# A change to a kernel

A Trainium2 kernel in raw Bass. Each change is traced through the code before it is run; then its result is given, and at the end why.

## The inputs

From the reference program:

~~~python
D_MODEL = 1024
BATCH = 1
SEQ = 256
DEPTH = 2
HEAD_DIM = 64
H_GDN = (3 * D_MODEL) // (8 * HEAD_DIM)
H_MOBA = D_MODEL // (4 * HEAD_DIM)
H_MLSTM = D_MODEL // HEAD_DIM - H_GDN - H_MOBA
W_GDN = H_GDN * HEAD_DIM
W_MOBA = H_MOBA * HEAD_DIM
W_MLSTM = H_MLSTM * HEAD_DIM
MIX_WIDTH = W_GDN + W_MOBA + W_MLSTM
CONV_WIDTH = 4
GDN_CHUNK = 64
MLSTM_CHUNK = 64
MOBA_BLOCK = 256
MOBA_TOPK = 3
MOBA_Q_BLOCK = 128
D_FF = 2816
N_SUB = 3
ALPHA = (2 * DEPTH) ** 0.25
BETA_INIT = (8 * DEPTH) ** -0.25
ADA_INIT = 0.1
LN_EPS = 1e-5
NORM_EPS = 1e-6
IN_SIZES = [3 * W_GDN, H_GDN, H_GDN, W_GDN,
            3 * W_MOBA,
            2 * W_MLSTM, W_MLSTM, H_MLSTM, H_MLSTM, W_MLSTM]
IN_SPLITS = [int(s) for s in np.cumsum(IN_SIZES)[:-1]]
D_IN = int(sum(IN_SIZES))
N_MEM = 256
DA_HEADS = 4
DA_HEAD_DIM = 64
DA_V_DIM = 2 * DA_HEAD_DIM
DA_WIDTH = DA_HEADS * DA_V_DIM
HG_HEADS = 4
HG_DK = 128
HG_DV = 128
HG_WIDTH = HG_HEADS * HG_DV
HG_CHUNK = 64
HG_MIN_FORGET = 1e-20
def setup_inputs(seed=0):
    out = dict(first_inputs(seed))
    for name, value in second_inputs(seed + 1).items():
        if name != "x":
            out[name + "_2"] = value
    return out
def setup_inputs(seed=0):
    import zlib
    import numpy as np
    out = dict(_drawn_inputs(seed))
    spreads = {}
    factors = {'gdn_norm': 25.454,
     'mlstm_i_bias': 64.0,
     'mlstm_norm': 7.145,
     'da_lambda_2': 3.352,
     'da_norm_g_2': 21.668,
     'hg_lb_fwd_2': 8.0,
     'hg_lb_bwd_2': 23.265,
     'hg_norm_g_2': 29.475,
     'conv_b_2': 6.688,
     'mem_2': 2.938,
     'w_mem_kv_2': 2.975}
    for name, (base, spread) in spreads.items():
        noise = np.random.default_rng([zlib.crc32(name.encode()), seed]).standard_normal(out[name].shape)
        drawn = base * np.exp(spread * noise) if base else spread * noise
        out[name] = __import__('jax').numpy.asarray(drawn.astype(out[name].dtype))
    for name, factor in factors.items():
        out[name] = (out[name] * factor).astype(out[name].dtype)
    return out
~~~

## The kernel

This version passes the check below. Parts that the changes do not touch are left out, as marked.

~~~python
import math
from contextlib import ExitStack
import numpy as np
import concourse.bass as bass
from concourse import mybir
F32 = mybir.dt.float32
F32R = mybir.dt.float32r
I32 = mybir.dt.int32
ALU = mybir.AluOpType
ACT = mybir.ActivationFunctionType
AX = mybir.AxisListType.X
ADD, SUB, MUL, MAX, MIN = ALU.add, ALU.subtract, ALU.mult, ALU.max, ALU.min
D = 1024
T = 256
FF = 2816
NF = FF // 128
ALPHA = 4 ** 0.25
CH = 2048
# ... lines 19 to 24 stand in the diff
        ("ada_b", 144), ("ln_g", 48), ("ln_b", 48), ("lin_g", 8), ("lin_b", 8), ("ln1_g", 16), ("ln1_b", 16),
        ("ln2_g", 16), ("ln2_b", 16), ("gconv", 72), ("mconv", 48), ("cw", 264), ("cb", 88), ("lbf", 8), ("lbb", 8),
# ... lines 27 to 32 left out
def mixer1_cols():
# ... lines 34 to 38 left out
    tm = [r(1152, 1164) + r(3468, 3480)]
# ... lines 40 to 44 left out
    out += [("tm", c) for c in tm[1:]]
    return out
def mixer2_cols():
# ... lines 48 to 53 stand in the diff
    def ffn(l, i):
        a = []
        for m in range(NF // 2):
            a += [("w13", l, i, 0, m), ("w13", l, i, 1, m)]
        return a
    wkv = [("wkv", l, n) for l in range(2) for n in range(4)]
# ... lines 60 to 78 stand in the diff
    return s
def weave(body, extra):
    out, n = [], 0
    for i, b in enumerate(body):
        out.append(b)
        while n < len(extra) * (i + 1) // len(body):
            out.append(extra[n])
            n += 1
    return out
# ... lines 88 to 93 left out
    S = np.zeros((len(SCHED), 128, CH), np.float32)
# ... lines 95 to 150 left out
    rows = []
# ... lines 152 to 158 left out
    cols = np.concatenate(rows, 0).T
    heads = np.zeros((2, 128, 2), np.float32)
# ... lines 161 to 166 left out
    vec = np.concatenate([a.reshape(-1, D) for a in (
        inp["ada_b"].reshape(2, 3, 3, D)[:, :, 2], inp["ln_g"], inp["ln_b"], inp["ln_in_g_2"][None], inp["ln_in_b_2"][None],
        inp["ln1_g_2"], inp["ln1_b_2"], inp["ln2_g_2"], inp["ln2_b_2"])], 0)
# ... lines 170 to 183 left out
VEC = dict(gate=0, ln_g=6, ln_b=12, lin_g=18, lin_b=19, ln1_g=20, ln1_b=22, ln2_g=24, ln2_b=26)
# ... lines 185 to 193 left out
class Queues:
    def __init__(self, nc, ctx):
        self.nc, self.ctx = nc, ctx
        self.sem, self.cnt, self.seen, self.q = {}, {}, {}, {}
        for e in ("pe", "dve", "act", "pool", "sp"):
            self.sem[e] = ctx.enter_context(nc.semaphore("s_" + e))
# ... lines 200 to 202 left out
    def op(self, e, fn, after, inc=True):
# ... lines 204 to 212 left out
    def dma(self, e, sem, out, in_, *after):
        if sem not in self.sem:
            self.sem[sem] = self.ctx.enter_context(self.nc.semaphore("d_" + sem))
            self.cnt[sem] = 0
        self.op(e, lambda g: g.dma_start(out, in_), after, inc=False)
        w, fn, _ = self.q[e][-1]
        self.q[e][-1] = (w, fn, (sem, 16))
        self.cnt[sem] += 16
        return (sem, self.cnt[sem])
    def wait(self, e, *after):
        self.op(e, None, after, inc=False)
    def now(self, *engines):
        return [(e, self.cnt[e]) for e in (engines or ("pe", "dve", "act", "pool")) if self.cnt[e]]
    def play(self, e, eng):
        for w, fn, inc in self.q[e]:
# ... lines 228 to 235 left out
        self.t, self.lo, self.hi, self.dep = t, lo, hi, dep
# ... lines 237 to 241 left out
    def get(self, shape, dt=F32, high=False):
        size = (int(np.prod(shape[1:])) * 4 + 31) // 32 * 32
        fr = sorted(self.free_)
        runs, i = [], 0
        while i < len(fr):
            j = i
            while j + 1 < len(fr) and fr[j + 1][0] == fr[j][1]:
                j += 1
            if fr[j][1] - fr[i][0] >= size:
                runs.append((fr[i][0], fr[j][1]))
            i = j + 1
        assert runs, ("full", shape, [(a, b - a) for a, b, _ in fr])
        lo = runs[-1][1] - size if high else runs[0][0]
        hi = lo + size
        dep, rest = [], []
        for a, b, t in fr:
            if b <= lo or a >= hi:
                rest.append((a, b, t))
                continue
            dep += t
            if a < lo:
                rest.append((a, lo, t))
            if b > hi:
                rest.append((hi, b, t))
        self.free_ = rest
        self.n += 1
        return Buf(self.nc.alloc_sbuf_tensor_at(f"t{self.n}", list(shape), dt, offset=lo), lo, hi, dep)
    def fits(self, shape):
        size = (int(np.prod(shape[1:])) * 4 + 31) // 32 * 32
        end, run = None, 0
        for a, b, _ in sorted(self.free_):
# ... lines 273 to 277 left out
    def put(self, buf, *after):
        self.free_.append((buf.lo, buf.hi, flat(after, [])))
# ... lines 280 to 283 left out
class Prog:
    def __init__(self, nc, ctx, dram):
        self.Q = Queues(nc, ctx)
        self.nc, self.dram = nc, dram
        self.M = Mem(nc, (nc.sbuf_base + 31) // 32 * 32, nc.sbuf_usable_end // 32 * 32)
# ... lines 289 to 294 left out
    def tt(self, e, out, a, b, o, *after):
        return self.Q.op(e, lambda g: g.tensor_tensor(out, a, b, o), after)
    def ts(self, e, out, a, s1, s2, o1, o2, *after):
        if s2 is None:
            return self.Q.op(e, lambda g: g.tensor_scalar(out, a, s1, None, o1), after)
        return self.Q.op(e, lambda g: g.tensor_scalar(out, a, s1, s2, o1, o2), after)
    def stt(self, out, a, s, b, o1, o2, *after):
        return self.Q.op("dve", lambda g: g.scalar_tensor_tensor(out=out, in0=a, scalar=s, in1=b, op0=o1, op1=o2), after)
    def act(self, out, a, f, *after, **k):
        return self.Q.op("act", lambda g: g.activation(out, a, f, **k), after)
# ... lines 305 to 314 left out
    def mm(self, out, l, r, start, stop, *after, inc=False, share=False):
        self.held += 1 + (l.dtype == F32)
        return self.Q.op("pe", lambda g: g.matmul(out, l, r, start=start, stop=stop, skip_group_check=share), after, inc=inc)
    def tr(self, out, a, *after, inc=False):
        self.held += 1
        n = a.shape[0]
        return self.Q.op("pe", lambda g: g.transpose(out, a, self.ident[0:n, 0:n]), after, inc=inc)
    def bank(self):
        i = next(i % 8 for i in range(self.pn, self.pn + 8) if self.pfree[i % 8] is not None)
        self.pn = i + 1
        t = self.pfree[i]
        self.pfree[i] = None
        return i, self.ps[i], t
    def done(self, i, *after):
        assert self.pfree[i] is None
        self.pfree[i] = flat(after, [])
    def mark(self, name):
        self.marks.append((name, self.held))
    def tap(self, name, ap, *after):
        if name in self.dram:
            self.xt_ = [self.xt_, self.Q.dma("sp", "tap", self.dram[name], ap, after, self.Q.now())]
    def start(self, first=0, last=None):
        Q, M = self.Q, self.M
        self.C = M.get([128, NCONST])
        self.COL = M.get([128, NROW])
        self.HD = M.get([128, 4])
        self.CV = M.get([128, 8])
        self.SC = M.get([128, 8])
        self.POS = M.get([128, 2], I32)
        self.X = M.get([128, 2, D])
        self.G = [M.get([128, D]) for _ in range(1)]
        self.ones = M.get([128, 128])
        self.AB = M.get([128, 16])
        self.acc = M.get([128, D])
        self.accfree = self.acct = None
        self.mod = [M.get([128, 3, 8]) for _ in range(2)]
        self.W = [M.get([128, CH]) for _ in range(NW)]
        self.H = [M.get([128, CH], F32R) for _ in range(NH)]
        self.L = [M.get([128, CH], F32R) for _ in range(NH)]
# ... lines 354 to 364 stand in the diff
        self.wfree = [[] for _ in range(NW)]
        self.hfree = [[] for _ in range(NH)]
        self.landed, self.ready, self.where = {}, {}, {}
        self.nd = self.np_ = self.nt = self.nh = self.rel = 0
        self.tasks = []
        self.lows = []
        self.pending = []
        self.gate_t = [[], []]
        self.mod_t = [{}, {}]
        self.tsc = self.act(self.SC[:, :], self.CV[:, :], ACT.Silu, self.tcv)
        for _ in range(NW):
# ... lines 376 to 384 left out
    def prepare(self):
# ... lines 386 to 394 left out
        else:
# ... lines 396 to 400 left out
            def low():
                t2 = self.tt("dve", self.L[h][:, 0:sz], self.W[w][:, 0:sz], self.H[h][:, 0:sz], SUB, t1)
                self.wfree[w] = [t1, t2]
                self.ready[n] = [t1, t2]
                self.load()
            self.lows.append(low)
            return
        self.load()
    def low(self):
# ... lines 410 to 418 stand in the diff
            self.nt += 1
        n = self.nt
        assert self.S[n] == what, (self.S[n], what)
# ... lines 422 to 427 left out
    def ahead(self, n, k):
        want = n
        while k and want + 1 < len(self.S):
            want += 1
            if self.S[want][0] != "ada":
                k -= 1
        while self.np_ <= min(want, len(self.S) - 1):
            if self.S[self.np_][0] != "ada" and self.nh - self.rel >= NH:
                assert self.np_ > n
                break
            self.prepare()
# ... lines 439 to 441 left out
    def beside(self, n=1):
        idle = 0
        while n and self.tasks and idle < len(self.tasks):
            g = self.tasks.pop(0)
            had = list(self.M.free_)
            r = next(g, "end")
            if r == "end":
                idle = 0
                continue
            self.tasks.append(g)
            if r == "wait":
                idle = idle + 1 if had == self.M.free_ else 0
            else:
# ... lines 455 to 460 stand in the diff
    def room(self, shape, dt=F32, **k):
# ... lines 462 to 475 stand in the diff
        Wv = rr(W[:, :], "p (k n) -> p k n", k=2)
        t = None
# ... lines 478 to 485 stand in the diff
        self.acct = t
        self.wfree[n % NW] = [t]
# ... lines 488 to 490 left out
        def columns():
# ... lines 492 to 502 left out
        def spread():
            xs = []
            for i in range(2):
                b, P, f = self.bank()
                s = slice(i * 512, i * 512 + 512)
                u = self.mm(P[:, :], self.ones[:, :], A[:, s], True, True, t, f, self.tones, inc=True)
                x = self.tt("dve", self.G[0][:, s], P[:, :], self.G[0][:, s], ADD, u, self.tgb)
                self.done(b, x)
# ... lines 511 to 517 stand in the diff
    def up(self, h, H, L, rd, xh, xl, xt, n, cb):
        Hv = rr(H[:, 0:8 * n], "p (k n) -> p k n", k=8)
        Lv = rr(L[:, 0:8 * n], "p (k n) -> p k n", k=8)
        for m in range(n // 128):
            b, P, f = self.bank()
            w = [rd, f]
            for k in range(8):
                w = [w, xt[k]]
                o = slice(m * 128, m * 128 + 128)
                self.mm(P[:, 0:T], Hv[:, k, o], xh[:, k, :], k == 0, False, w)
                self.mm(P[:, 0:T], Hv[:, k, o], xl[:, k, :], False, False)
                t = self.mm(P[:, 0:T], Lv[:, k, o], xh[:, k, :], False, k == 7, inc=k == 7)
                w = []
# ... lines 531 to 539 stand in the diff
        Lv = rr(L[:, 0:8 * n], "p (k n) -> p k n", k=8)
        for a in range(2):
            b, P, f = self.bank()
            w = [rd, f]
            for k in range(8):
                w = [w, xt[k]]
                o = slice(a * 128, a * 128 + 128)
                self.mm(P[:, 0:n], xh[:, k, o], Hv[:, k, :], k == 0, False, w)
                self.mm(P[:, 0:n], xh[:, k, o], Lv[:, k, :], False, False)
                t = self.mm(P[:, 0:n], xl[:, k, o], Hv[:, k, :], False, k == 7, inc=k == 7)
                w = []
# ... lines 551 to 586 stand in the diff
            t.append(self.Q.op("dve", lambda g, i=i: g.bn_stats(st[:, a, 4 + 6 * i:10 + 6 * i], r[:, a, i * 512:i * 512 + 512]), after))
# ... lines 588 to 604 stand in the diff
        w = self.abfree
        if mod is None:
            t1 = self.cp("dve", A, g, self.tc2, w)
            t2 = self.cp("dve", B, b, self.tc2, w)
            return [t1, t2]
        p, l, j = mod
        m = self.mod[p]
        tm = [v for k, v in self.mod_t[p].items()]
        t1 = self.tt("dve", A, g, m[:, 1, :], MUL, tm, self.tc2, w)
        t2 = self.tt("dve", B, b, m[:, 1, :], MUL, tm, self.tc2, w)
# ... lines 615 to 683 stand in the diff
        hh = M.get([128, NF, T], F32R)
        hl = M.get([128, NF, T], F32R)
        sa = M.get([128, 4, T])
        hf = M.get([128, 2, T])
        ht = {}
        sfree = [sa.dep] * 4
        hfr = [hf.dep] * 2
        late = []
# ... lines 692 to 694 left out
        for m in range(NF // 2):
# ... lines 696 to 701 left out
            def on_b(k, P, t):
# ... lines 703 to 707 left out
                def split():
                    t2 = self.cp("act", hh[:, f, :], hf[:, u, :], t1, hh.dep)
                    t3 = self.tt("dve", hl[:, f, :], hf[:, u, :], hh[:, f, :], SUB, t2, hl.dep)
# ... lines 711 to 714 left out
            h, H, L, rd = self.take(("w13", l, i, 0, m))
            self.up(h, H, L, rd, self.XH, self.XL, xt, 256, on_a)
            h, H, L, rd = self.take(("w13", l, i, 1, m))
            t = self.up(h, H, L, rd, self.XH, self.XL, xt, 256, on_b)
        flush()
# ... lines 720 to 730 stand in the diff
        hl = M.get([128, NF, T], F32R)
        ya = M.get([128, 4, T])
        yb = M.get([128, 2, T])
        hf = M.get([128, 2, T])
        ht = {}
        afree, bfree, hfr = [ya.dep] * 4, [yb.dep] * 2, [hf.dep] * 2
        late = []
# ... lines 738 to 747 left out
        for m in range(NF // 2):
# ... lines 749 to 757 left out
            def on_b(k, P, t):
# ... lines 759 to 764 left out
                def split():
                    t3 = self.cp("act", hh[:, f, :], hf[:, u, :], t2, hh.dep)
# ... lines 767 to 771 left out
            h, H, L, rd = self.take(("wup", l, 0, m))
            self.up(h, H, L, rd, self.XH, self.XL, xt, 256, on_a)
            h, H, L, rd = self.take(("wup", l, 1, m))
            t = self.up(h, H, L, rd, self.XH, self.XL, xt, 256, on_b)
        flush()
# ... lines 777 to 787 stand in the diff
        self.gate_bias(l, 1)
        cols = mixer1_cols()
        gt = M.get([128, 2, 128])
# ... lines 791 to 798 left out
        t1 = self.mset("pool", vx[:, :, :, :], 1.0, vx.dep)
        tg = {}
# ... lines 801 to 825 left out
        tm, mix, rows = {}, [], []
        late = []
# ... lines 828 to 844 left out
        for n, (kind, c) in enumerate(cols):
# ... lines 846 to 852 left out
            else:
# ... lines 854 to 870 left out
                te = self.tokmajor(h, H, L, rd, self.XH, self.XL, xt, w, tmcb)
        M.put(self.XH, te)
        M.put(self.XL, te)
        self.mark("mix.tasks")
# ... lines 875 to 888 stand in the diff
        mk = lambda s: M.get(s)
        RT, RB, RC, DC = mk([128, 2, 2, 128]), mk([128, T]), mk([128, T]), mk([128, 4])
        self.PSEL = mk([128, 9, 128])
# ... lines 892 to 894 left out
        A, B, y, e, gl, G, Mx, ir, dd = (mk([128, T + 1]) for _ in range(9))
        for t in (RB, RC, DC, A, B, y, Mx, ir):
            z.append(self.mset("pool", t[:, :], 0.0, t.dep))
        b, P, f = self.bank()
# ... lines 899 to 939 left out
        o.append(self.act(B[q1, w], Mx[q1, 1:T + 1], ACT.Exp, tM, scale=-1.0))
        t = self.act(y[q2, w], G[q0, w], ACT.Exp, tG)
        o.append(self.tt("dve", B[q2, w], y[q2, w], A[q2, w], MUL, t, tb))
        g4 = G[q1, w][:, 63:T:64]
# ... lines 944 to 950 stand in the diff
                t = self.tr(P[:, (2 * i + a) * 128:(2 * i + a) * 128 + 128], S[:, a * 128:a * 128 + 128], o, f, inc=i + a == 2)
        trt = self.cp("act", rr(RT[:, :, :, :], "p i a c -> p (i a c)"), P[:, :], t, RT.dep)
        self.done(b, trt)
        for x in (A, B, y, e, gl, G, Mx, ir, dd):
# ... lines 955 to 1004 left out
        tmp = yield from self.room([128, T])
        tf = tmp.dep
# ... lines 1007 to 1019 left out
        Q, M = self.Q, self.M
# ... lines 1021 to 1023 left out
        tn = []
# ... lines 1025 to 1157 left out
        ts_ = self.mset("pool", S2[:, :, :], 0.0, S2.dep)
# ... lines 1159 to 1197 left out
        mh, ml = mix
        sq = yield from self.room([128, 2, 384])
        ms = yield from self.room([128, 4, 6])
        tf = []
# ... lines 1202 to 1213 left out
        Q, M = self.Q, self.M
        S = yield from self.room([128, 4, 384])
# ... lines 1216 to 1246 left out
        mh, ml = mix
# ... lines 1248 to 1261 left out
    def mlstm(self, l, cq, tq, vx, so, ready, rows, mix, tm):
        Q, M = self.Q, self.M
# ... lines 1264 to 1276 left out
        b, P, f = self.bank()
# ... lines 1278 to 1286 left out
        ks = yield from self.room([128, 2, 384])
# ... lines 1288 to 1295 left out
        ts_ = self.mset("pool", Cx[:, :, :], 0.0, Cx.dep)
        tn = []
# ... lines 1298 to 1326 left out
        tf = []
        while not mix:
            yield "wait"
        mh, ml = mix
        for a in range(2):
# ... lines 1332 to 1345 left out
            tf.append(self.tt("dve", h6(hc[:, a, :]), h6(hc[:, a, :]), bc(s[:, a, 6, :], 64), MUL, t))
            yield
# ... lines 1348 to 1354 stand in the diff
        qs = M.get([128, 4, T])
        K2 = M.get([128, 2, 4, T])
# ... lines 1357 to 1362 left out
        R = {}
# ... lines 1364 to 1391 left out
        tmx, mix = {}, []
# ... lines 1393 to 1409 left out
        for n in range(18):
            h, H, L, rd = self.take(("win2", l, n))
# ... lines 1412 to 1418 left out
        while not M.fits([128, 12, T]):
            assert self.beside(), M.free_
        mh = M.get([128, 12, T], F32R, high=True)
        while not M.fits([128, 12, T]):
# ... lines 1423 to 1440 stand in the diff
        M.put(mf, t1, t2)
        xt = [[t1, t2]] * 8
        self.mkv = []
        for l in range(2):
# ... lines 1445 to 1447 left out
            for n in range(4):
                h, H, L, rd = self.take(("wkv", l, n))
# ... lines 1450 to 1460 left out
            ts_ = [Q.dma("pool", f"kv{l}", self.dram["kv"][l, :, 1024 * i:1024 * i + 1024], rr(b[:, :, :], "p k t -> p (k t)"), o)
# ... lines 1462 to 1470 left out
        Q, M = self.Q, self.M
# ... lines 1472 to 1485 left out
    def hg_levels(self, l, lb, qs, K2, B2, tq, tf, R):
        Q, M = self.Q, self.M
        lo = 2.0 ** -63
        E = M.get([128, 2, 4, T])
# ... lines 1490 to 1511 left out
        A = M.get([128, 8, 128])
# ... lines 1513 to 1533 left out
        todo.append(lambda t=t: meet(KL[1], qs, self.ident, [t, tq], 1))
# ... lines 1535 to 1564 left out
        Q, M = self.Q, self.M
        A, ta, tk, tb, E = R["attn"]
# ... lines 1567 to 1596 left out
        for _ in range(6):
# ... lines 1598 to 1623 left out
        tf = []
        while not mix:
            yield "wait"
        mh, ml = mix
# ... lines 1628 to 1660 left out
    def rotary(self):
        Q, M = self.Q, self.M
        self.CS = M.get([128, 2, 2, 8])
        z = M.get([128, 2, 4, 8])
        p = M.get([128, 2])
        t = self.cp("dve", p[:, :], self.POS[:, :], self.tpos, p.dep)
        out = []
        c1 = 6.28125
        c2 = float(np.float32(np.round((2 * math.pi - c1) * 2 ** 20) / 2 ** 20))
        c3 = 2 * math.pi - c1 - c2
        big = 1.5 * 2 ** 23
        for a in range(2):
            x, k, r, y = (z[:, a, i, :] for i in range(4))
            t1 = self.ts("dve", x, self.freq, p[:, a:a + 1], None, MUL, None, t, self.tc, z.dep)
            t2 = self.ts("dve", k, x, 1 / (2 * math.pi), None, MUL, None, t1)
            t2 = self.ts("dve", k, k, big, None, ADD, None, t2)
            t2 = self.ts("dve", k, k, -big, None, ADD, None, t2)
            t2 = self.stt(r, k, -c1, x, MUL, ADD, t2)
            t2 = self.stt(r, k, -c2, r, MUL, ADD, t2)
            t2 = self.stt(r, k, -c3, r, MUL, ADD, t2)
            t2 = self.ts("dve", r, r, 3.1415925, -3.1415925, MIN, MAX, t2)
            out.append(self.act(self.CS[:, 1, a, :], r, ACT.Sin, t2, self.CS.dep))
            t3 = self.ts("dve", y, r, -1.0, None, MUL, None, t2)
            t3 = self.tt("dve", y, y, r, MAX, t3)
            t3 = self.ts("dve", y, y, -1.0, math.pi / 2, MUL, ADD, t3)
            out.append(self.act(self.CS[:, 0, a, :], y, ACT.Sin, t3, self.CS.dep))
        M.put(z, out)
        M.put(p, out)
        self.tcs = out
# ... lines 1690 to 1696 left out
        Q, M = self.Q, self.M
# ... lines 1698 to 1707 left out
        tm = yield from self.room([128, 2, 4, 16, 8])
# ... lines 1709 to 1773 left out
        tf = []
        while not mix:
            yield "wait"
        mh, ml = mix
# ... lines 1778 to 1790 left out
    def memory(self, l, xq, tx, mix, tmx):
        Q, M = self.Q, self.M
# ... lines 1793 to 1798 left out
        mh, ml = mix
# ... lines 1800 to 1833 left out
        back.pop(0)()
        for x in (pp, mx, pT, xq, mk, mv):
# ... lines 1836 to 1847 stand in the diff
        out = []
        for f in range(8):
# ... lines 1850 to 1853 left out
            t3 = self.tt("dve", self.XL[:, f, :], tmp[:, s, :], self.XH[:, f, :], SUB, t2, t1, self.XL.dep)
            tf[s] = t3
            out.append([t1, t3])
        self.mod_t[p] = {"free": out}
# ... lines 1858 to 1884 stand in the diff
        g, b = ROW[n + "_g"] + 8 * i, ROW[n + "_b"] + 8 * i
# ... lines 1886 to 1915 stand in the diff
        Q.wait("sp", t)
def build(nc, dram, keep=None):
    ctx = ExitStack()
    with ctx:
# ... lines 1920 to 1928 left out
        def _(e):
            p.Q.play("sp", e)
        @block.tensor
        def _(e):
            p.Q.play("pe", e)
        @block.vector
        def _(e):
# ... lines 1936 to 1942 left out
def kernel(**inputs):
# ... lines 1944 to 1950 left out
    dram = {k[3:]: nc.dram_tensor(k, v.shape, _mybir.dt.from_np(v.dtype), kind="ExternalInput").ap() for k, v in arrays.items()}
    out = nc.dram_tensor("out_0", (2, 128, D), F32, kind="ExternalOutput").ap()
    dram["out"] = out
    dram["kv"] = nc.dram_tensor("kv", (2, 128, 2048), F32, kind="Internal").ap()
# ... lines 1955 to 1957 left out
~~~

## The check

Each version is built for the chip and then run in the instruction-level simulator with its race detector on. The run must end, and the outputs must be finite and agree with the reference within bounds. A version can fail by a data race, a semaphore race, a deadlock, NaN or inf, wrong values, a read of memory that it has not written, or a refusal by the build. The simulator fills memory that was never written with NaN and refuses most reads of bytes that still belong to an earlier tile.

## Change 1, to the kernel above

~~~diff
--- before.py
+++ after.py
@@ -19,6 +19,8 @@
 NW = 4
 NH = 3
 NEG = -1e30
+GATE_PAUSE = 5
+STEPS = 1
 def row_index():
     at, n = {}, 0
     for name, rows in (
@@ -48,6 +50,8 @@
     r = lambda a, b: list(range(a, b))
     order = [1536, 2048, 2560, 3072, 3584, 0, 512, 1024, 4096]
     return [r(o + h, o + h + 256) for o in order for h in (0, 256)]
+ADA = {(0, 0): [(0, 1), (0, 2)], (0, 1): [], (0, 2): [(1, 0), (1, 1)], (1, 0): [(1, 2)], (1, 1): [], (1, 2): []}
+WOUT2 = [2, 3, 4, 5, 0, 1]
 def schedule():
     s = []
     ada = lambda l, j, v: [("ada", l, j, v, q) for q in range(4)]
@@ -60,19 +64,19 @@
     s += weave(ada(0, 0, 0) + ada(0, 0, 1), wkv)
     for l in range(2):
         for j in range(3):
-            nxt = (l, j + 1) if j < 2 else (l + 1, 0)
-            late = ada(*nxt, 0) + ada(*nxt, 1) if nxt[0] < 2 else []
-            gate = ada(l, j, 2)
+            extra = ada(l, j, 2)
+            for nl, nj in ADA[l, j]:
+                extra += ada(nl, nj, 0) + ada(nl, nj, 1)
             if j == 1:
                 body = [("win", l, n) for n in range(len(mixer1_cols()))]
-                tail = [("wout", l, k) for k in range(4)]
-                s += weave(body, gate + late) + tail
+                s += weave(body, extra) + [("wout", l, k) for k in range(4)]
             else:
-                s += weave(ffn(l, j // 2), gate + late)
-                s += [("w2", l, j // 2, k) for k in range(NF // 2)]
+                w2 = [("w2", l, j // 2, k) for k in range(NF // 2)]
+                n = len(extra) * 2 // 3
+                s += weave(ffn(l, j // 2), extra[:n]) + weave(w2[:8], extra[n:]) + w2[8:]
     for l in range(2):
         s += [("win2", l, n) for n in range(18)]
-        s += [("wout2", l, k) for k in range(6)]
+        s += [("wout2", l, k) for k in WOUT2]
         for m in range(NF // 2):
             s += [("wup", l, 0, m), ("wup", l, 1, m)]
         s += [("wdn", l, k) for k in range(NF // 2)]
@@ -354,11 +358,16 @@
         const = lambda k: self.C[:, CW[k][0]:CW[k][0] + CW[k][1]]
         self.ident, self.neg, self.causal, self.lvl, self.both = (const(k) for k in ("ident", "neg", "causal", "lvl", "both"))
         self.ones64, self.rmask, self.freq, self.sgn, self.mhalf = (const(k) for k in ("ones64", "rmask", "freq", "sgn", "mhalf"))
-        self.tc = Q.dma("act", "c", self.C[:, :], self.dram["cst"])
+        self.tcv = Q.dma("act", "cv", self.CV[:, :], self.dram["c"])
+        self.memf = M.get([128, 8, T])
+        self.xf = M.get([128, 8, T])
+        self.tmf = Q.dma("act", "mem", self.memf[:, :, :], self.dram["memT"])
         self.tc2 = Q.dma("act", "c2", self.COL[:, :], self.dram["cols"])
-        self.th = Q.dma("act", "h", self.HD[:, :], self.dram["heads"])
-        self.tcv = Q.dma("act", "cv", self.CV[:, :], self.dram["c"])
-        self.tpos = Q.dma("act", "pos", self.POS[:, :], self.dram["pos"])
+        self.txf = Q.dma("act", "xf", self.xf[:, :, :], self.dram["xT"])
+        self.tc = Q.dma("pool", "c", self.C[:, :], self.dram["cst"])
+        self.th = Q.dma("pool", "h", self.HD[:, :], self.dram["heads"])
+        self.tpos = Q.dma("pool", "pos", self.POS[:, :], self.dram["pos"])
+        self.xt_ = [Q.dma("pool", "x", self.X[:, a, :], self.dram["x"][a]) for a in range(2)][-1:]
         self.tones = self.mset("pool", self.ones[:, :], 1.0)
         self.S = SCHED[first:last]
         self.first = first
@@ -410,9 +419,7 @@
         while self.lows:
             self.lows.pop(0)()
     def take(self, what):
-        pend, self.pending = self.pending, []
-        for f in pend:
-            f()
+        self.settle(2)
         while self.S[self.nt][0] == "ada":
             while self.np_ <= self.nt:
                 self.prepare()
@@ -455,6 +462,17 @@
                 idle = 0
                 n -= 1
         return idle == 0
+    def need(self, made):
+        def of(k):
+            while k not in made:
+                assert self.beside()
+            return made[k]
+        return of
+    def once(self, first, fin):
+        def run(banks):
+            first()
+            return fin(banks)
+        return run
     def finish_tasks(self):
         while self.tasks:
             assert self.beside() or not self.tasks, ([(g.gi_code.co_name, g.gi_yieldfrom.gi_frame.f_lineno) for g in self.tasks], [(a, b - a) for a, b, _ in sorted(self.M.free_)])
@@ -462,14 +480,19 @@
         while not self.M.fits(shape):
             yield "wait"
         return self.M.get(shape, dt, **k)
+    def settle(self, age=0):
+        pend, self.pending = self.pending, []
+        for n, f in pend:
+            if n + 1 >= age:
+                f()
+            else:
+                self.pending.append((n + 1, f))
     def flush(self):
         while self.nt < len(self.S) and self.S[self.nt][0] == "ada":
             while self.np_ <= self.nt:
                 self.prepare()
             self.nt += 1
-        pend, self.pending = self.pending, []
-        for f in pend:
-            f()
+        self.settle()
     def ada_chunk(self, n, c, W):
         _, l, j, v, q = c
         A = self.acc
@@ -478,8 +501,7 @@
         for i in range(2):
             k = 2 * q + i
             if k == 0:
-                while self.pending:
-                    self.pending.pop(0)()
+                self.settle()
                 t = self.ts("dve", A[:, :], Wv[:, i, :], self.SC[:, 0:1], None, MUL, None, self.landed[n], self.tsc, self.accfree)
             else:
                 t = self.stt(A[:, :], Wv[:, i, :], self.SC[:, k:k + 1], A[:, :], MUL, ADD, t or self.acct, self.landed[n])
@@ -511,7 +533,7 @@
                 xs.append(self.ts("dve", self.G[0][:, s], self.G[0][:, s], 1.0, 0.5 if j != 1 else 1.0, ADD, MUL, x))
             self.gate_t[0] = xs
             self.accfree = [u]
-        self.pending.append(columns if v < 2 else spread)
+        self.pending.append((0, columns if v < 2 else spread))
     def gate_bias(self, l, j):
         self.tgb = self.Q.dma("pool", "gb", self.G[0][:, :], self.dram["vec"][VEC["gate"] + l * 3 + j:VEC["gate"] + l * 3 + j + 1, :].to_broadcast([128, D]),
                               self.gate_free)
@@ -531,9 +553,9 @@
             self.done(b, cb(m, P, t))
             self.low()
             if m < n // 128 - 1:
-                self.beside()
+                self.beside(STEPS)
         self.release(h, t)
-        self.beside()
+        self.beside(STEPS)
         return t
     def tokmajor(self, h, H, L, rd, xh, xl, xt, n, cb):
         Hv = rr(H[:, 0:8 * n], "p (k n) -> p k n", k=8)
@@ -551,36 +573,46 @@
             self.done(b, cb(a, P, t))
             self.low()
             if a == 0:
-                self.beside()
+                self.beside(STEPS)
         self.release(h, t)
-        self.beside()
+        self.beside(STEPS)
         return t
-    def down(self, keys, nk, hh, hl, ht):
-        B = [self.bank() for _ in range(4)]
-        w = {i: B[i][2] for i in range(4)}
-        last = max(0, len(keys) - NH)
+    def down(self, keys, ks, hh, hl, ht, fin, tail=NH):
+        B = [list(self.bank()) for _ in range(4)]
+        last = max(0, len(keys) - tail)
         groups = [[c] for c in range(last)] + [list(range(last, len(keys)))]
+        k0, k1 = ks[0], ks[-1]
         for group in groups:
             got = [self.take(keys[c]) for c in group]
             for a in range(2):
-                for c, (h, H, L, rd) in zip(group, got):
+                for i, (c, (h, H, L, rd)) in enumerate(zip(group, got)):
                     Hv = rr(H[:, :], "p (k n) -> p k n", k=2)
                     Lv = rr(L[:, :], "p (k n) -> p k n", k=2)
                     for kk in range(2):
-                        k = 2 * c + kk
+                        k = ks[2 * c + kk]
                         xh, xl = hh[:, k, a * 128:a * 128 + 128], hl[:, k, a * 128:a * 128 + 128]
                         for n in range(2):
                             P = B[2 * a + n][1]
                             s = slice(n * 512, n * 512 + 512)
-                            self.mm(P[:, :], xh, Hv[:, kk, s], k == 0, False, rd, ht(k), w[2 * a + n])
+                            self.mm(P[:, :], xh, Hv[:, kk, s], k == k0, False, rd, ht(k), B[2 * a + n][2] if k == k0 else None)
                             self.mm(P[:, :], xh, Lv[:, kk, s], False, False)
-                            t = self.mm(P[:, :], xl, Hv[:, kk, s], False, k == nk - 1, inc=(k == nk - 1) or (kk == 1 and n == 1))
-                            if k == nk - 1:
-                                w[2 * a + n] = t
+                            t = self.mm(P[:, :], xl, Hv[:, kk, s], False, k == k1, inc=(k == k1) or (kk == 1 and n == 1))
+                            if k == k1:
+                                B[2 * a + n][2] = t
                     if a == 1:
                         self.release(h, t)
+                        if len(group) > 1 and i < len(group) - 1:
+                            self.ahead(self.np_ - 1, 1)
+                            self.low()
+                    if len(group) > 1 and a == 1 and i == len(group) - 2:
+                        next(fin)
+                if len(group) > 1 and a == 0:
+                    fin = fin(B)
+                    next(fin)
                 self.low()
-        return [(B[i][0], B[i][1], w[i]) for i in range(4)]
+        for out in fin:
+            pass
+        return out
     def stats(self, r, st, a, *after):
         t = []
         for i in range(2):
@@ -588,17 +620,6 @@
         t = self.Q.op("dve", lambda g: g.bn_aggr(st[:, a, 0:2], st[:, a, 4:16]), t)
         t = self.ts("pool", st[:, a, 2:3], st[:, a, 1:2], 1e-5, None, ADD, None, t)
         return self.tt("pool", st[:, a, 3:4], st[:, a, 2:3], self.mhalf[:, 0:1], ALU.pow, t, self.tc)
-    def norm(self, r, st, a, tr, g, b, tgb, fast=False):
-        if a == 0:
-            t = self.ts("dve", r[:, a, :], r[:, a, :], st[:, a, 0:1], st[:, a, 3:4], SUB, MUL, tr)
-        else:
-            t = self.ts("dve", st[:, a, 2:3], st[:, a, 0:1], st[:, a, 3:4], -1.0, MUL, MUL, tr)
-            t = self.act(r[:, a, :], r[:, a, :], ACT.Identity, t, scale=st[:, a, 3:4], bias=st[:, a, 2:3])
-        def affine():
-            e = "dve" if fast else "pool"
-            t1 = self.tt(e, self.X[:, a, :], r[:, a, :], g, MUL, t, tgb, self.xfree)
-            return self.tt(e, self.X[:, a, :], self.X[:, a, :], b, ADD, t1)
-        return t, affine
     def fold(self, cols):
         A, B = self.AB[:, 0:8], self.AB[:, 8:16]
         g, b, mod = cols
@@ -615,69 +636,90 @@
         t2 = self.tt("dve", B, B, m[:, 0, :], ADD, t2)
         self.mod_t[p] = {"free": [t1, t2]}
         return [t1, t2]
-    def to_cols(self, r, tr, tab):
-        tmp = self.M.get([128, 2, T])
-        self.XH = self.M.get([128, 8, T], F32R, high=True)
-        self.XL = self.M.get([128, 8, T], F32R, high=True)
-        tf = [tmp.dep, tmp.dep]
-        out = []
-        for f in range(8):
+    def to_cols(self, r, a, tr, tab, out):
+        tmp, XH, XL = self.tmp, self.XH, self.XL
+        c = slice(a * 128, a * 128 + 128)
+        for f in range(0, 8, 2):
             b, P, fr = self.bank()
+            for i in range(2):
+                u = self.tr(P[:, i * 128:i * 128 + 128], r[:, a, (f + i) * 128:(f + i) * 128 + 128], tr, fr, self.tc, inc=i == 1)
+            s = f // 2 % 2
+            t1, t2 = [], []
+            for i in range(2):
+                A, B = self.AB[:, f + i:f + i + 1], self.AB[:, 8 + f + i:9 + f + i]
+                p = P[:, i * 128:i * 128 + 128]
+                t1.append(self.act(XH[:, f + i, c], p, ACT.Identity, u, tab, XH.dep, scale=A, bias=B))
+                t2.append(self.ts("dve", tmp[:, s, i, :], p, A, B, MUL, ADD, u, tab, tmp.dep if f < 4 and a == 0 else self.tmpf[s]))
+            t3 = self.tt("dve", XL[:, f:f + 2, c], tmp[:, s, :, :], XH[:, f:f + 2, c], SUB, t2, t1, XL.dep)
+            self.tmpf[s] = t3
+            self.done(b, t1, t2)
+            for i in range(2):
+                out[f + i] += [t1, t3]
+    def half_norm(self, R, src, st, a, ts_, dep):
+        t1 = self.ts("dve", st[:, a, 2:3], st[:, a, 0:1], st[:, a, 3:4], -1.0, MUL, MUL, ts_)
+        t1 = self.act(R[:, a, 0:512], src[:, a, 0:512], ACT.Identity, t1, dep, scale=st[:, a, 3:4], bias=st[:, a, 2:3])
+        t2 = self.ts("dve", R[:, a, 512:D], src[:, a, 512:D], st[:, a, 0:1], st[:, a, 3:4], SUB, MUL, ts_, dep)
+        return [t1, t2]
+    def post(self, gate, rows, cols, again=None):
+        Q, M = self.Q, self.M
+        def run(banks):
+            self.settle()
+            self.mark("post")
+            R = M.get([128, 2, D])
+            n_gb = 4 if again else 2
+            GB = M.get([128, n_gb, D])
+            st = M.get([128, 2, 16])
+            rws = rows + (again or [])
+            tg = [Q.dma("pool", "lg", GB[:, i, :], self.dram["vec"][r:r + 1, :].to_broadcast([128, D]), GB.dep, Q.now("dve")) for i, r in enumerate(rws)]
+            out = [[] for _ in range(8)]
+            if cols is not None:
+                tab = self.fold(cols)
+                self.tmp = M.get([128, 2, 2, 128])
+                self.tmpf = [None, None]
+                self.XH = M.get([128, 8, T], F32R, high=True)
+                self.XL = M.get([128, 8, T], F32R, high=True)
+            X, xt, free = self.X, [], []
             for a in range(2):
-                u = self.tr(P[:, a * 128:a * 128 + 128], r[:, a, f * 128:f * 128 + 128], tr[a], fr, self.tc, inc=a == 1)
-            s = f % 2
-            A, B = self.AB[:, f:f + 1], self.AB[:, 8 + f:9 + f]
-            t1 = self.act(self.XH[:, f, :], P[:, 0:T], ACT.Identity, u, tab, self.XH.dep, scale=A, bias=B)
-            t2 = self.ts("dve", tmp[:, s, :], P[:, 0:T], A, B, MUL, ADD, u, tab, tf[s], t1)
-            t3 = self.tt("dve", self.XL[:, f, :], tmp[:, s, :], self.XH[:, f, :], SUB, t2, t1, self.XL.dep)
-            tf[s] = t3
-            self.done(b, t1, t2)
-            out.append([t1, t3])
-        self.abfree = out
-        self.M.put(tmp, out)
-        return out
-    def post(self, banks, gate, rows, cols, last=False):
-        self.mark("post")
-        Q, M = self.Q, self.M
-        R = M.get([128, 2, D])
-        GB = M.get([128, 2, D])
-        st = M.get([128, 2, 16])
-        tg = [Q.dma("pool", "lg", GB[:, i, :], self.dram["vec"][rows[i]:rows[i] + 1, :].to_broadcast([128, D]), GB.dep, Q.now("dve")) for i in range(2)]
-        ts_ = []
-        for i, (b, P, t) in enumerate(banks):
-            a, n = divmod(i, 2)
-            s = slice(n * 512, n * 512 + 512)
-            if gate:
-                t = self.tt("dve", R[:, a, s], P[:, :], self.G[0][:, s], MUL, t, self.gate_t[0], R.dep)
-                self.done(b, t)
-                t = self.stt(R[:, a, s], self.X[:, a, s], ALPHA, R[:, a, s], MUL, ADD, t, self.xt_)
-            else:
-                t = self.stt(R[:, a, s], self.X[:, a, s], ALPHA, P[:, :], MUL, ADD, t, self.xt_, R.dep)
-                self.done(b, t)
-            ts_.append(t)
-            if n == 1:
+                ts_ = []
+                for n in range(2):
+                    b, P, t = banks[2 * a + n]
+                    s = slice(n * 512, n * 512 + 512)
+                    if gate:
+                        t = self.tt("dve", R[:, a, s], P[:, :], self.G[0][:, s], MUL, t, self.gate_t[0], R.dep)
+                        self.done(b, t)
+                        t = self.stt(R[:, a, s], X[:, a, s], ALPHA, R[:, a, s], MUL, ADD, t, self.xt_)
+                    else:
+                        t = self.stt(R[:, a, s], X[:, a, s], ALPHA, P[:, :], MUL, ADD, t, self.xt_, R.dep)
+                        self.done(b, t)
+                    ts_.append(t)
                 ts_.append(self.stats(R, st, a, ts_, st.dep))
+                free += ts_
+                tn = self.half_norm(R, R, st, a, ts_, None)
+                e = "dve" if again or cols is None else "pool"
+                t = self.tt(e, X[:, a, :], R[:, a, :], GB[:, 0, :], MUL, tn, tg)
+                t = self.tt(e, X[:, a, :], X[:, a, :], GB[:, 1, :], ADD, t)
+                if again:
+                    ts_ = self.stats(X, st, a, t, tn)
+                    tn = self.half_norm(R, X, st, a, ts_, t)
+                    t = self.tt("pool", X[:, a, :], R[:, a, :], GB[:, 2, :], MUL, tn, tg)
+                    t = self.tt("pool", X[:, a, :], X[:, a, :], GB[:, 3, :], ADD, t)
+                xt.append(t)
                 if a == 0:
-                    self.ahead(self.np_ - 1, 1)
-                    self.low()
-        self.gate_free = ts_
-        self.xfree = ts_
-        tn, tx = [], []
-        if cols is not None:
-            tab = self.fold(cols)
-        for a in range(2):
-            t1, t2 = self.norm(R, st, a, ts_, GB[:, 0, :], GB[:, 1, :], tg, fast=cols is None)
-            tn.append(t1)
-            tx.append(t2)
-        self.xt_ = [f() for f in tx]
-        out = None
-        if cols is not None:
-            out = self.to_cols(R, tn, tab)
-        M.put(R, Q.now())
-        M.put(GB, Q.now())
-        M.put(st, Q.now())
-        return out
-    def ffn1(self, l, i, xt):
+                    yield
+                if cols is not None:
+                    self.to_cols(R, a, tn, tab, out)
+                if a == 0:
+                    yield
+            self.gate_free = free
+            self.xt_ = xt
+            if cols is not None:
+                self.abfree = out
+                M.put(self.tmp, out)
+            for b in (R, GB, st):
+                M.put(b, Q.now())
+            yield out
+        return run
+    def ffn1(self, l, i, xt, fin):
         self.mark("ffn1")
         M = self.M
         self.gate_bias(l, 2 * i)
@@ -720,11 +762,11 @@
         M.put(self.XH, t)
         M.put(self.XL, t)
         self.mark("w2")
-        banks = self.down([("w2", l, i, k) for k in range(NF // 2)], NF, hh, hl, lambda k: ht[k])
+        out = self.down([("w2", l, i, k) for k in range(NF // 2)], range(NF), hh, hl, lambda k: ht[k], fin)
         for b in (hh, hl, sa, hf):
             M.put(b, self.Q.now())
-        return banks
-    def ffn2(self, l, xt):
+        return out
+    def ffn2(self, l, xt, fin):
         self.mark("ffn2")
         M = self.M
         hh = M.get([128, NF, T], F32R)
@@ -777,11 +819,11 @@
         M.put(self.XH, t)
         M.put(self.XL, t)
         self.mark("wdn")
-        banks = self.down([("wdn", l, k) for k in range(NF // 2)], NF, hh, hl, lambda k: ht[k])
+        out = self.down([("wdn", l, k) for k in range(NF // 2)], range(NF), hh, hl, lambda k: ht[k], fin)
         for b in (hh, hl, ya, yb, hf):
             M.put(b, self.Q.now())
-        return banks
-    def mixer1(self, l, xt):
+        return out
+    def mixer1(self, l, xt, fin):
         self.mark("mixer1")
         Q, M = self.Q, self.M
         COL = self.COL
@@ -875,14 +917,17 @@
         mh = M.get([128, 8, T], F32R, high=True)
         ml = M.get([128, 8, T], F32R, high=True)
         mix += [mh, ml]
-        self.finish_tasks()
-        for b in (*rows[0][:4], gt, self.PSEL):
-            M.put(b, Q.now())
+        while 1 not in tm:
+            assert self.beside()
         self.mark("mix.wout")
-        banks = self.down([("wout", l, k) for k in range(4)], 8, mh, ml, lambda k: tm[k])
+        def end():
+            self.finish_tasks()
+            for b in (*rows[0][:4], gt, self.PSEL):
+                M.put(b, Q.now())
+        out = self.down([("wout", l, k) for k in range(4)], range(8), mh, ml, self.need(tm), self.once(end, fin), 2)
         M.put(mh, Q.now("pe"))
         M.put(ml, Q.now("pe"))
-        return banks
+        return out
     def gate_rows(self, l, gt, tg):
         Q, M = self.Q, self.M
         z = []
@@ -944,7 +989,8 @@
         t = self.tt("dve", ir[q1, 0:4], g4, Mx[q1, 0:T:64], ADD, r, o)
         t = self.tt("dve", ir[q1, 4:8], ir[q1, 0:4], Mx[q1, 64:T + 1:64], SUB, t)
         tdc = self.act(DC[q1, :], ir[q1, 4:8], ACT.Exp, t)
-        yield
+        for _ in range(GATE_PAUSE):
+            yield
         b, P, f = self.bank()
         for i, S in enumerate((A, B)):
             for a in range(2):
@@ -1348,7 +1394,7 @@
         yield from self.to_mix(hc, tf, 5, lambda i: self.COL[:, ROW["mnorm"] + 3 * l + i:ROW["mnorm"] + 3 * l + i + 1], mh, ml, tm, 3)
         for b in (nd, hc, sq, s, so):
             M.put(b, Q.now())
-    def mixer2(self, l, xt):
+    def mixer2(self, l, xt, fin):
         self.mark("mixer2")
         Q, M = self.Q, self.M
         XH, XL = self.XH, self.XL
@@ -1423,18 +1469,19 @@
             assert self.beside(), M.free_
         mix += [mh, M.get([128, 12, T], F32R, high=True)]
         mh, ml = mix
-        self.finish_tasks()
+        while 5 not in tmx:
+            assert self.beside()
         self.mark("wout2")
-        banks = self.down([("wout2", l, k) for k in range(6)], 12, mh, ml, lambda k: tmx[k])
+        ks = [2 * k + i for k in WOUT2 for i in range(2)]
+        out = self.down([("wout2", l, k) for k in WOUT2], ks, mh, ml, self.need(tmx), self.once(self.finish_tasks, fin), 2)
         M.put(mh, Q.now("pe"))
         M.put(ml, Q.now("pe"))
-        return banks
+        return out
     def memory_kv(self):
         Q, M = self.Q, self.M
-        mf = M.get([128, 8, T])
+        mf, t = self.memf, self.tmf
         eh = M.get([128, 8, T], F32R)
         el = M.get([128, 8, T], F32R)
-        t = Q.dma("act", "mem", mf[:, :, :], self.dram["memT"], mf.dep)
         fl = lambda b: rr(b[:, :, :], "p k t -> p (k t)")
         t1 = self.cp("act", fl(eh), fl(mf), t, eh.dep)
         t2 = self.tt("dve", fl(el), fl(mf), fl(eh), SUB, t1, el.dep)
@@ -1836,12 +1883,10 @@
             M.put(x, Q.now())
     def first_input(self, p, l, j):
         Q, M = self.Q, self.M
-        xf = M.get([128, 8, T])
+        xf, tx = self.xf, self.txf
         tmp = M.get([128, 2, T])
         self.XH = M.get([128, 8, T], F32R, high=True)
         self.XL = M.get([128, 8, T], F32R, high=True)
-        tx = Q.dma("act", "xf", xf[:, :, :], self.dram["xT"], xf.dep)
-        self.xt_ = [Q.dma("act", "x", self.X[:, a, :], self.dram["x"][a]) for a in range(2)][-1:]
         tm = [v for k, v in self.mod_t[p].items() if k != "free"]
         A, B = self.mod[p][:, 1, :], self.mod[p][:, 0, :]
         tf = [tmp.dep] * 2
@@ -1858,27 +1903,6 @@
         M.put(xf, out)
         M.put(tmp, out)
         return out
-    def renorm(self, cols):
-        self.mark("renorm")
-        Q, M = self.Q, self.M
-        R = M.get([128, 2, D])
-        GB = M.get([128, 2, D])
-        st = M.get([128, 2, 16])
-        v = VEC["lin_g"]
-        tg = [Q.dma("pool", "lg", GB[:, i, :], self.dram["vec"][v + i:v + i + 1, :].to_broadcast([128, D]), GB.dep) for i in range(2)]
-        tab = self.fold(cols)
-        tn, tx = [], []
-        for a in range(2):
-            ts_ = self.stats(self.X, st, a, self.xt_, st.dep)
-            t = self.ts("dve", R[:, a, :], self.X[:, a, :], st[:, a, 0:1], st[:, a, 3:4], SUB, MUL, ts_, R.dep)
-            t1 = self.tt("pool", self.X[:, a, :], R[:, a, :], GB[:, 0, :], MUL, t, tg)
-            tx.append(self.tt("pool", self.X[:, a, :], self.X[:, a, :], GB[:, 1, :], ADD, t1))
-            tn.append(t)
-        self.xt_ = tx
-        out = self.to_cols(R, tn, tab)
-        for b in (R, GB, st):
-            M.put(b, Q.now())
-        return out
     def rowsof(self, n, i):
         return [VEC[n + "_g"] + i, VEC[n + "_b"] + i]
     def colsof(self, n, i):
@@ -1886,30 +1910,26 @@
         return self.COL[:, g:g + 8], self.COL[:, b:b + 8]
     def run(self, until=None):
         Q = self.Q
-        self.gate_free = self.xfree = self.abfree = None
+        self.gate_free = self.abfree = None
         self.start()
         self.memory_kv()
         self.flush()
         xt = self.first_input(0, 0, 0)
+        self.rotary()
         for l in range(2):
-            banks = self.ffn1(l, 0, xt)
-            xt = self.post(banks, True, self.rowsof("ln", 3 * l), (*self.colsof("ln", 3 * l), ((3 * l + 1) % 2, l, 1)))
+            xt = self.ffn1(l, 0, xt, self.post(True, self.rowsof("ln", 3 * l), (*self.colsof("ln", 3 * l), ((3 * l + 1) % 2, l, 1))))
             self.tap(f"x{3 * l}", self.X[:, :, :], self.xt_)
-            banks = self.mixer1(l, xt)
-            xt = self.post(banks, True, self.rowsof("ln", 3 * l + 1), (*self.colsof("ln", 3 * l + 1), ((3 * l + 2) % 2, l, 2)))
+            xt = self.mixer1(l, xt, self.post(True, self.rowsof("ln", 3 * l + 1), (*self.colsof("ln", 3 * l + 1), ((3 * l + 2) % 2, l, 2))))
             self.tap(f"x{3 * l + 1}", self.X[:, :, :], self.xt_)
-            banks = self.ffn1(l, 1, xt)
-            cols = (*self.colsof("ln", 3 * l + 2), (1, 1, 0)) if l == 0 else None
-            xt = self.post(banks, True, self.rowsof("ln", 3 * l + 2), cols)
-            self.tap(f"x{3 * l + 2}", self.X[:, :, :], self.xt_)
-        self.rotary()
-        xt = self.renorm((*self.colsof("lin", 0), None))
+            if l == 0:
+                fin = self.post(True, self.rowsof("ln", 2), (*self.colsof("ln", 2), (1, 1, 0)))
+            else:
+                fin = self.post(True, self.rowsof("ln", 5), (*self.colsof("lin", 0), None), self.rowsof("lin", 0))
+            xt = self.ffn1(l, 1, xt, fin)
         for l in range(2):
-            banks = self.mixer2(l, xt)
-            xt = self.post(banks, False, self.rowsof("ln1", l), (*self.colsof("ln1", l), None))
+            xt = self.mixer2(l, xt, self.post(False, self.rowsof("ln1", l), (*self.colsof("ln1", l), None)))
             self.tap(f"y{2 * l}", self.X[:, :, :], self.xt_)
-            banks = self.ffn2(l, xt)
-            xt = self.post(banks, False, self.rowsof("ln2", l), (*self.colsof("ln2", l), None) if l == 0 else None, last=l == 1)
+            xt = self.ffn2(l, xt, self.post(False, self.rowsof("ln2", l), (*self.colsof("ln2", l), None) if l == 0 else None))
             self.tap(f"y{2 * l + 1}", self.X[:, :, :], self.xt_)
         for a in range(2):
             t = Q.dma("sp", "out", self.dram["out"][a], self.X[:, a, :], self.xt_)
~~~

### Trace

1. Hunks in order.
- `GATE_PAUSE`, `STEPS`, `ADA`, `WOUT2`: new constants.
- `schedule`: ada chunks placed by `ADA`, a third woven into `w2[:8]`; `wout2` reordered.
- `start`: `memf`, `xf` allocated; DMAs on semaphores `c`, `h`, `pos`, `x` move to pool.
- `take`, `settle`, `flush`, `ada_chunk`: `pending` holds `(age, f)`.
- `need`, `once`: new helpers.
- `up`, `tokmajor`: `beside(STEPS)`.
- `down`: takes `ks`, `fin`, `tail`; four banks; drives `fin`.
- `norm` and `renorm` removed.
- `to_cols`: per half `a`, one bank per pair of `f`; `tmp`, `XH`, `XL`.
- `half_norm`, `post`: generator; `R`, `GB`, `st`, semaphore `lg`.
- `ffn1`, `ffn2`, `mixer1`, `mixer2`: pass `fin`.
- `gate_rows`: five yields.
- `memory_kv`, `first_input`, `run`: moved loads; `rotary` earlier.

2. `to_cols`, first trip, `a = 0`, `f = 0`. Two transposes write `P[:, 0:128]` and `P[:, 128:256]` of one bank, and `u` is the token of the second. Then, for `i` in 0 and 1:
- `t1.append(self.act(XH[:, f + i, c], p, ACT.Identity, u, tab, XH.dep, ...))`
- `t2.append(self.ts("dve", tmp[:, s, i, :], p, A, B, MUL, ADD, u, tab, tmp.dep if f < 4 and a == 0 else self.tmpf[s]))`

Both read `p`, 128 partitions, so all four quadrants of that bank.

3. Does anything keep the ScalarE read apart from the VectorE read? The removed line was `self.ts("dve", tmp[:, s, :], P[:, 0:T], A, B, MUL, ADD, u, tab, tf[s], t1)`, ending in `t1`. The new `ts` does not name `t1`. Its waits are these:
- `u` is a pe token.
- `tab` is the pair of dve tokens from `fold`.
- `tmp.dep` holds tokens issued before the allocation, so before these activations.
- `self.tmpf[s]` is `t3` from two trips earlier. At `a = 0`, `f = 4` it is `t3` of `f = 0`, which covers activations on an earlier bank only. At the last trip, `a = 1`, `f = 6`, it is `t3` of `f = 2`.

The activations wait on `u`, `tab` and `XH.dep`, none of which is this trip's `t2`. The first VectorE wait on `t1` is in `t3`, issued after both `ts` reads. When `u` fires, both engines may read the bank at once.

4. Is a read against a read a fault? The Trainium skill, page "PSUM — Partial Sum Buffer", states that two engines on one bank and quadrant at once raise `PSUM_COLLISION`. ScalarE read against VectorE read is included, whether the columns are the same or disjoint, and colliding readers mostly get wrong data. Its rule is to guard by bank and quadrant with semaphores. This kernel places its own waits through `Queues.op`. The body of `op` is left out; its printed arguments are the engine, the function, `after` and `inc`. The conflict stands on all 8 trips of every `post` that has `cols`, first at the end of `ffn1(0, 0, ...)`.

5. What runs before that point?
- `start`: the moved DMAs carry no cast, and each keeps its own semaphore. The two `x` DMAs share one, and `[-1:]` keeps the token at 32, the full count.
- `memf` and `xf` are 8 KiB per partition each and are fresh. `memory_kv` waits on `self.tmf`, and `first_input` takes `tx = self.txf`.
- `rotary`: it waits on `self.tpos`, `self.tc`, `p.dep`, `z.dep` and `self.CS.dep`. `CS`, 128 bytes, is now held throughout.
- Space: `R`, `GB`, `XH` and `XL` (8 KiB each, but `GB` 16 KiB with `again`) are now taken while `hh` and `hl` (22 KiB each) are held, after the old `XH` and `XL` are put back. `NCONST` and `NROW` are left out, so the total cannot be formed.

6. Does reordering the ada chunks clobber `self.mod`? It has two buffers.
- `ADA[0, 0]` computes both (0, 1) and (0, 2) in the first `ffn1`. `extra` has 4 + 8 + 8 = 20 chunks and `n = 13`. Chunks 0 to 12 are woven into the w13 part, and chunks 13 to 19 into `w2[:8]`.
- `run` reads parity 1 for (0, 1) and parity 0 for (0, 2). Parity 0 was last read in `first_input`, which sets `"free"`, so the two can coexist.
- For (0, 2): (1, 0) uses parity 1 and (1, 1) uses 4 % 2 = 0, both already folded.
- For (1, 0): (1, 2) uses parity 1, folded in the preceding `post`.

Parities alternate without overlap. `columns` is left out. `tm = [v for k, v in self.mod_t[p].items()]` collects what was written, and `self.settle()` opens `run`.

7. `down` for `w2`, 11 keys, `tail = 3`, so `last = 8`. Groups are `[0]` to `[7]`, then `[8, 9, 10]`.
- The last woven chunk follows `w2[7]` and is consumed by the take of key 8.
- With `a = 0`, `k` runs 16 to 21. At `k1 = 21` both `B[0][2]` and `B[1][2]` get incrementing tokens.
- `fin = fin(B)` and `next(fin)` run half 0 up to the first `yield`.
- At `a = 1`, `i = 1`, `next(fin)` runs `to_cols` for half 0. It uses banks other than `B[2]` and `B[3]`, which stay marked taken, so the open accumulations keep their written-bits.
- `for out in fin` then reads `banks[2]` and `banks[3]` after their tokens are updated, since `B` holds lists.

The start flag is `k == k0`; in `mixer2` that is `ks[0] = 4`, with `k1 = 3` last. The sequencing is sound, and step 3's conflict is issued at that second `next(fin)`.

8. `post`, remaining accesses.
- `half_norm` splits `R` at column 512 between act and dve. Both follow `ts_`, which holds the last `stats` token. The act bias `st[:, a, 2:3]` is ordered by `t1`.
- The removed `self.xfree` guarded writes to `X`. `tn` now follows the `stt` reads of `X[:, a]` through `ts_`.
- The `lg` DMAs share a semaphore, with tokens such as 16 and 32. The multiplies pass all of `tg` and the adds wait on the multiplies, so the full count is in the wait, and `Q.now("dve")` precedes the issue.
- With `again`, the second `half_norm` writes `R` after `t`, the last reader of `R`. `GB` has four rows there.
- With `cols is None`, `out` is a list of empty lists that no later line uses.
- `tmp[:, s, :, :]` is `[128, 2, 128]` and matches `XH[:, f:f + 2, c]`. Both halves of `c` are written before `up` waits on `xt[k]`.

Nothing further appears here.

9. `need` and `once`. `mixer1` starts `down` once key 1 is in `tm`, and later keys are pulled through `beside()` while four banks are held. The tasks then share four banks; their bank counts are left out. `end` frees task memory before `run` allocates. These places come after step 3's access in execution order.

10. Weighing. The dropped `t1` leaves a ScalarE read and a VectorE read of one bank and quadrant with no semaphore between them, in the first `post`. That absence holds on every schedule and is printed in full. A space or bank shortage at build time would come earlier, but it cannot be established from the printed lines. The forecast is a PSUM bank conflict in `to_cols`.

Verdict before the run: it fails with a data race (chance of passing: 9 in 100).

### Result

The version failed with a data race.

~~~text
PsumBankConflict: PSUM bank conflict (core 0): DVE READ(ps0) and the earlier Activation READ(ps0) both use PSUM bank 0, partitions 0-31, and nothing orders them: the earlier instruction is Activation instruction #124 and engine DVE is only synchronized with Activation instructions through #122.
Prior Instruction I-20976 : ACT Activation out=[dt.float32r@t46_94_set+256:[[2048, 128], [1, 128]]] in=[dt.float32@ps0_set+128:[[512, 128], [1, 128]], dt.float32@t10_58_set+9:[[16, 128], [1, 1]], dt.float32@t10_58_set+1:[[16, 128], [1, 1]], 0] func=ActivationFunctionType.Identity  update:S[s_act]++1
Current Instruction I-16549 : DVE TensorScalarPtr wait:S[s_pe]>=91 out=[dt.float32@t45_93_set:[[512, 128], [1, 128]]] in=[dt.float32@ps0_set:[[512, 128], [1, 128]], dt.float32@t10_58_set:[[16, 128], [1, 1]], dt.float32@t10_58_set+8:[[16, 128], [1, 1]]] op0=AluOpType.mult reverse0=False op1=AluOpType.add reverse1=False apply_transpose=False is_tensor_scalar_addr=False is_scalar_tensor_tensor=False is_tensor_tensor_scan=False negate_second_output=False  update:S[s_dve]++1
~~~

## Trying a fix

Step 3 found this: Activation #124, `ps0_set+128`, is the `i = 1` activation, and the DVE read at `ps0_set` is the `i = 0` `ts`. The repair must put both activations before either `ts`; waiting inside the shared loop would leave the second activation unordered.

~~~diff
--- before.py
+++ after.py
@@ -650,5 +650,8 @@
                 p = P[:, i * 128:i * 128 + 128]
                 t1.append(self.act(XH[:, f + i, c], p, ACT.Identity, u, tab, XH.dep, scale=A, bias=B))
-                t2.append(self.ts("dve", tmp[:, s, i, :], p, A, B, MUL, ADD, u, tab, tmp.dep if f < 4 and a == 0 else self.tmpf[s]))
+            for i in range(2):
+                A, B = self.AB[:, f + i:f + i + 1], self.AB[:, 8 + f + i:9 + f + i]
+                p = P[:, i * 128:i * 128 + 128]
+                t2.append(self.ts("dve", tmp[:, s, i, :], p, A, B, MUL, ADD, u, tab, t1, tmp.dep if f < 4 and a == 0 else self.tmpf[s]))
             t3 = self.tt("dve", XL[:, f:f + 2, c], tmp[:, s, :, :], XH[:, f:f + 2, c], SUB, t2, t1, XL.dep)
             self.tmpf[s] = t3
~~~

Both VectorE reads now wait for both ScalarE reads, and `done` still holds the bank until all four finish. Each engine keeps its instruction order, no allocation changes, and the activations wait on none of these reads, so no cycle forms. The remaining risk is a later fault that this early stop hid, most likely in the tasks that now overlap `down` or in left-out lines such as `columns`. Chance of passing: 84 in 100.

The patched version passed the check.

The pass confirms the cause and shows no second fault in the simulator; the patched version was not run on a chip. The patch cures the fault by real waits and gives up only the two engines' overlap within one bank. The cause's "must put both activations before either `ts`" is too strong: both `ts` first, with the activations waiting on `t2`, would also order the reads. No other printed place shows this slip.

## Why change 1 failed

The rule comes from the Trainium skill, page "PSUM — Partial Sum Buffer": two engines on one bank and quadrant collide, read against read and disjoint columns included. In the passing kernel one activation read all 256 columns of a trip, and the single `ts` ended in `tf[s], t1`, so its read came after that one. On a chip (not run), overlapping reads raise `PSUM_COLLISION` and mostly return wrong data, by that page.

The trace in hindsight. The forecast before the first run was right. Steps 3 and 4 decided it, and both hold.

One statement in step 8 is false: with `again`, the `t` passed to the second `half_norm` is the add of `GB[:, 1, :]`, which reads `X`, and the last reader of `R` before it is the multiply. The add waits on that multiply, so the order that step 8 concludes still holds.

Step 4 rested on the left-out body of `Queues.op`; the report's line that DVE is only synchronized with Activation instructions through #122 confirms that it adds no wait covering Activation #124. Step 6 rested on the left-out `columns`, steps 5 and 9 on unformed space and bank totals. The run began, so the build refused nothing, and the patched version's pass shows that the places in steps 5 to 9 raise no fault in the simulator.

To carry over. When a raw Bass change rewrites code in which two engines access one PSUM bank, compare the wait lists before and after. Check that each access on one engine, read or write, is ordered by waits, direct or through other instructions, against all of the other engine's accesses to that bank and quadrant, even at disjoint columns.
